# A change to a kernel

A Trainium2 kernel in Tile for eight cores. Each change is traced through the code before it is run; then its result is given, and at the end why.

## The inputs

From the reference program:

~~~python
D_MODEL = 1024
BATCH = 1
SEQ = 256
DEPTH = 2
GRID_W = 64
CTX_LEN = 256
N_MIXERS = 2
EPS = 1e-6
N_MOD = 6
M_HEADS = 8
M_DK = 64
M_DV = 128
M_CHUNK = 64
M_CONV = 3
M_F_BIAS = 3.5
H_HEADS = 8
H_DK = 128
H_DV = 128
H_CHUNK = 32
FFN_HIDDEN = 2816
N_EXPERTS = 8
TOP_K = 2
EXPERT_HIDDEN = 2816
F32 = jnp.float32
kernel_name = 'hybrid_mlstm_hgrn2_moe_dit'
_drawn_inputs = setup_float32
def setup_float32(seed: int = 0) -> dict:
    key = jax.random.key(0)
    keys = jax.random.split(key, 24)
    D = D_MODEL
    n_even = (DEPTH + 1) // 2
    n_odd = DEPTH // 2
    m_in = 2 * M_HEADS * M_DK + 2 * M_HEADS * M_DV + 4 * M_HEADS
    h_in = 3 * H_HEADS * H_DK + 2 * H_HEADS * H_DV
    def nrm(k, shape, scale):
        return jax.random.normal(k, shape, jnp.float32) * scale
    gate_offset = jnp.tile(jnp.array([0.0, M_F_BIAS, 0.0, M_F_BIAS], jnp.float32)[:, None], (1, M_HEADS))
    return {
        'x': nrm(keys[0], (BATCH, SEQ, D), 1.0),
        'c': nrm(keys[1], (BATCH, D), 1.0),
        'ctx': nrm(keys[2], (BATCH, CTX_LEN, D), 1.0),
        'c_ctx': nrm(keys[3], (D,), 1.0),
        'mod_w': nrm(keys[4], (DEPTH, D, N_MOD * D), 0.5 * D ** -0.5),
        'mod_b': nrm(keys[5], (DEPTH, N_MOD * D), 0.02),
        'norm_g': 1.0 + nrm(keys[6], (DEPTH, 4, D), 0.1),
        'm_w_in': nrm(keys[7], (n_even, D, m_in), D ** -0.5),
        'm_b_gate': gate_offset + nrm(keys[8], (n_even, 4, M_HEADS), 0.5),
        'm_w_conv': nrm(keys[9], (n_even, M_CONV, 2 * M_HEADS * M_DK), M_CONV ** -0.5),
        'm_g_head': 1.0 + nrm(keys[10], (n_even, M_HEADS * M_DV), 0.1),
        'm_w_out': nrm(keys[11], (n_even, M_HEADS * M_DV, D), (M_HEADS * M_DV) ** -0.5),
        'h_w_in': nrm(keys[12], (n_odd, D, h_in), D ** -0.5),
        'h_b_f': nrm(keys[13], (n_odd, 2, H_HEADS * H_DK), 0.1),
        'h_lb_raw': nrm(keys[14], (n_odd, 2, H_HEADS * H_DK), 1.0),
        'h_g_head': 1.0 + nrm(keys[15], (n_odd, H_HEADS * H_DV), 0.1),
        'h_w_out': nrm(keys[16], (n_odd, H_HEADS * H_DV, D), (H_HEADS * H_DV) ** -0.5),
        'f_w_gu': nrm(keys[17], (n_even, D, 2 * FFN_HIDDEN), D ** -0.5),
        'f_w_down': nrm(keys[18], (n_even, FFN_HIDDEN, D), FFN_HIDDEN ** -0.5),
        'e_w_router': nrm(keys[19], (n_odd, D, N_EXPERTS), D ** -0.5),
        'e_b_router': nrm(keys[20], (n_odd, N_EXPERTS), 0.01),
        'e_w_gu': nrm(keys[21], (n_odd, N_EXPERTS, D, 2 * EXPERT_HIDDEN), D ** -0.5),
        'e_w_down': nrm(keys[22], (n_odd, N_EXPERTS, EXPERT_HIDDEN, D), EXPERT_HIDDEN ** -0.5),
    }
def setup_float32(seed=0):
    import zlib
    import numpy as np
    out = dict(_drawn_inputs(seed))
    spreads = {}
    factors = {'h_b_f': 2.876, 'e_b_router': 8.0}
    for name, (base, spread) in spreads.items():
        noise = np.random.default_rng([zlib.crc32(name.encode()), seed]).standard_normal(out[name].shape)
        drawn = base * np.exp(spread * noise) if base else spread * noise
        out[name] = jnp.asarray(drawn.astype(out[name].dtype))
    for name, factor in factors.items():
        out[name] = (out[name] * factor).astype(out[name].dtype)
    return out
def setup_inputs():
    return {k: jnp.asarray(v).astype(jnp.bfloat16) for k, v in setup_float32(0).items()}
~~~

## The kernel

This version passes the check below. Parts that the changes do not touch are left out, as marked.

~~~python
import numpy as np
import ml_dtypes
import concourse.bass as bass
import concourse.tile as tile
from concourse import mybir
BF = mybir.dt.bfloat16
HF = mybir.dt.float16
F32 = mybir.dt.float32
U32 = mybir.dt.uint32
ACT = mybir.ActivationFunctionType
ALU = mybir.AluOpType
GROUPS = [list(range(8))]
ALL = ("core_a", "core_b", "hbm")
EPS = 1e-6
KMAP = list(range(8))
FAR = 4096.0
WN = (2, 1, 1)
CAP = 128
def input_shard_spec():
    return {
        "c": (None, ALL),
        "c_ctx": (ALL,),
# ... lines 23 to 47 left out
    c1 = np.concatenate([ident, cauf, caub, suff, sufb, ones, selh, selq], 1)
# ... lines 49 to 60 left out
        same = (sp // (2 * h)) == blk
# ... lines 62 to 67 left out
    def perm(m):
        return m[:, pos][:, :, pos]
# ... lines 70 to 76 left out
def kernel(tc, ins, outs, dbg=None):
    nc = tc.nc
    v, sc, gp, pe, sy = nc.vector, nc.scalar, nc.gpsimd, nc.tensor, nc.sync
# ... lines 80 to 86 left out
    def dump(name, ap):
        if dbg is not None and name in dbg:
            gp.dma_start(out=dbg[name][tuple(slice(None) for _ in ap.shape)], in_=ap)
    def bcast(ap_row, n):
        return ap_row.partition_broadcast(n)
    from contextlib import ExitStack
    es = ExitStack()
    W = es.enter_context(tc.sbuf_pool(name="W", bufs=1))
    egu = [None] * 8
    O_EARLY = 56320
    O_A = 90112
    parts = W.tile([17, 12288], HF, name="parts", offset=O_EARLY)
    X = W.tile([128, 4, 1024], BF, name="X", offset=O_EARLY + 24576)
    modw = W.tile([128, 2, 6144], BF, name="modw", offset=O_A)
    mwin = W.tile([128, 8, 416], BF, name="mwin", offset=O_A + 24576)
    mwout = W.tile([128, 8, 1024], BF, name="mwout", offset=O_A + 31232)
    class Arena:
        def __init__(self, base, size):
            self.cur, self.end = base, base + size
        def tile(self, shape, dt, name, at=None):
            n = int(np.prod(shape[1:])) * mybir.dt.size(dt)
            n = (n + 31) // 32 * 32
            off = self.cur if at is None else at
            if at is None:
                self.cur += n
            assert off + n <= self.end, (name, off + n, self.end)
            return W.tile(shape, dt, name=name, offset=off)
    K = es.enter_context(tc.sbuf_pool(name="K", bufs=1))
    C1 = K.tile([128, 896], BF, name="C1")
    C3 = K.tile([128, 512], F32, name="C3")
# ... lines 117 to 120 left out
    identf, pair2, quad, iota = [C3[:, i * 128:(i + 1) * 128] for i in range(4)]
    ps = es.enter_context(tc.psum_pool(name="ps", bufs=7))
    psx = es.enter_context(tc.psum_pool(name="psx", bufs=1))
    def bank(dt=F32, n=512):
        return ps.tile([128, n], dt, name="bank", tag="bank")
    def side_bank():
        return psx.tile([128, 512], F32, name="side", tag="side")
    LNEXP, SILU = "natural_log_exp_and_others", "silu_and_others"
    tab = {"load": None, "uses": []}
    def behind(inst, first):
        tc.add_manual_dep(inst.ins, first.ins.name, mybir.DependencyInfo(mybir.DependencyClass.NoSync, mybir.DependencyReason.DATA), reason="order")
    def table(name, *also):
        ld = sc.preload_act_table_set(name)
        for u in tab["uses"] + list(also) + ([tab["load"]] if tab["load"] else []):
            behind(ld, u)
        tab["load"], tab["uses"] = ld, []
    def act(out, in_, func, **kw):
        r = sc.activation(out=out, in_=in_, func=func, **kw)
        if func in (ACT.Exp, ACT.Ln, ACT.Silu, ACT.Tanh):
            behind(r, tab["load"])
            tab["uses"].append(r)
        return r
    def sigmoid(dst, src, tmp, first=None):
        a = act(tmp, src, ACT.Exp, scale=-1.0)
        if first is not None:
            behind(a, first)
        act(tmp, tmp, ACT.Ln, bias=1.0)
        act(dst, tmp, ACT.Exp, scale=-1.0)
    def keep_warm(n, *first, cols=512):
        b = side_bank()
        for _ in range(n):
            m = pe.matmul(b[:, 0:cols], lhsT=ident, rhs=C1[:, 0:cols], start=True, stop=True)
            for f in first:
                behind(m, f)
        return m
    def warm_on(ap, n=2):
        b = side_bank()
        for _ in range(n):
            pe.matmul(b[:], lhsT=ap[:, 0:128], rhs=ap, start=True, stop=True)
    def after(dma, ins):
        tc.add_manual_dep(dma.ins, ins.ins.name, mybir.DependencyInfo(mybir.DependencyClass.Sync, mybir.DependencyReason.DATA), reason="pace")
    silc = K.tile([128, 32], HF, name="silc")
    v.memset(silc[:], 0.0)
    epst = K.tile([128, 1], F32, name="epst")
    v.memset(epst[:], EPS)
    craw = K.tile([128, 2], BF, name="craw")
# ... lines 167 to 170 left out
    sc.dma_start(out=C1[:], in_=c1d[:, :])
# ... lines 172 to 176 left out
    gp.dma_start(out=parts[16:17, :], in_=ins["mod_b"].rearrange("a d -> (a d)").unsqueeze(0))
    ngr = K.tile([8, 1024], BF, name="ngr")
    sc.dma_start(out=ngr[:], in_=ins["norm_g"].rearrange("a b d -> (a b) d"))
    identh = K.tile([128, 128], HF, name="identh")
    v.tensor_copy(out=identh[:], in_=ident)
    gbias = K.tile([128, 1], BF, name="gbias")
    v.memset(gbias[:], 0.0)
    for i, g in enumerate((0, 2, 1, 3)):
        gp.dma_start(out=gbias[32 * i:32 * i + 1, :], in_=ins["m_b_gate"][0, g:g + 1, 0:1])
    wconv = K.tile([128, 3], BF, name="wconv")
    ghm = K.tile([128, 128], BF, name="ghm")
    ghh = K.tile([128, 128], BF, name="ghh")
    oneh = K.tile([128, 8], F32, name="oneh")
    hbf = K.tile([1, 256], BF, name="hbf")
    brt = K.tile([32, 8], BF, name="brt")
    wrt = K.tile([128, 8, 8], BF, name="wrt")
    res = K.tile([128, 8, 64], F32, name="res")
    resb = K.tile([64, 1024], BF, name="resb")
    gq = K.tile([128, 3, 256], BF, name="gq")
# ... lines 196 to 200 left out
        for (dst, src, n) in ((0, pid * 64, 64), (64, 512 + pid * 64, 64), (128, 1024 + pid * 128, 128), (256, 2048 + pid * 128, 128)):
            after(sy.dma_start(out=mwin[:, :, dst:dst + n], in_=win[:, :, bass.ds(src, n)]), gate)
        after(sy.dma_start(out=C3[:], in_=c3d[:, :]), gate)
        after(sy.dma_start(out=modw[:, 0, 2048:6144], in_=ins["mod_w"][0, :, 2048:6144]), gate)
        after(sy.dma_start(out=modw[:, 1, :], in_=ins["mod_w"][1]), gate)
        after(sy.dma_start(out=ghm[:], in_=bcast(ins["m_g_head"][0, :], 128)), gate)
        after(sy.dma_start(out=mwout[:], in_=ins["m_w_out"][0].rearrange("(k p) c -> p k c", p=128)), gate)
        after(sy.dma_start(out=resb[0:32, :], in_=ins["x"][0, bass.ds(pid * 32, 32), :]), gate)
        after(sy.dma_start(out=resb[32:64, :], in_=ins["ctx"][0, bass.ds(pid * 32, 32), :]), gate)
        for q in range(4):
            after(sy.dma_start(out=gq[q * 32:q * 32 + 32, :, :], in_=ins["norm_g"][1, 1:4, q * 256:q * 256 + 256].partition_broadcast(32)), gate)
    neghalf = K.tile([128, 4], F32, name="neghalf")
    v.memset(neghalf[:], -0.5)
    zeros = K.tile([128, 512], F32, name="zeros")
    v.memset(zeros[:], 0.0)
    onesf = K.tile([128, 128], F32, name="onesf")
    v.memset(onesf[:], 1.0)
    junk = K.tile([128, 1024], BF, name="junk")
    def allgather(dst, src, pat, **sizes):
        with tc.collective(replica_groups=GROUPS, shared_outs=[dst], sems=1) as cc:
            (r,) = cc.sems
            inc = cc.remote_dma_broadcast_einops(dst, src, remote_sem=r, repeat=pat, sizes=sizes or None)
            cc.wait_inc(r, inc, acquire=[dst])
    def alltoall(dst, src, pat, **sizes):
        with tc.collective(replica_groups=GROUPS, shared_outs=[dst], sems=1) as cc:
            (r,) = cc.sems
            inc = cc.remote_dma_broadcast_einops(dst, src, remote_sem=r, rearrange=pat, sizes=sizes or None)
            cc.wait_inc(r, inc, acquire=[dst])
    def pow_rstd(dst, src, n, scale):
        act(dst, src, ACT.Ln, scale=scale, bias=epst[0:dst.shape[0], :])
        act(dst, dst, ACT.Exp, scale=-0.5)
    sigc = K.tile([128, 2], F32, name="sigc")
    sigmoid(sigc[:], craw[:], sigc[:])
    silc_ins = v.tensor_tensor(out=silc[:, 0:2], in0=sigc[:], in1=craw[:], op=ALU.mult)
    pm0 = W.tile([128, 512], HF, name="pm0", offset=50176)
    pm1 = W.tile([128, 2560], HF, name="pm1", offset=51200)
    def mod_part(pm, c0, c1, copy=None):
        n = (c1 - c0) // 2048
        first = None
        for g in range(n):
            b = bank()
            for q in range(4):
                col = c0 + (g * 4 + q) * 512
                m = pe.matmul(b[32 * q:32 * q + 32, :], lhsT=silc[:], rhs=modw[:, col // 6144, col % 6144:col % 6144 + 512],
                              start=True, stop=True, tile_position=(0, 32 * q))
                first = first or m
            tab["pm_copy"] = (copy or sc.copy)(out=pm[:, g * 512:(g + 1) * 512], in_=b[:])
        with tc.collective(replica_groups=GROUPS, shared_outs=[parts[0:16, c0:c1]], sems=1) as cc:
            (r,) = cc.sems
            inc = 0
            dst = parts[0:16, c0:c1].rearrange("p (g q f) -> p g q f", q=4, f=512)
            for q in range(4):
                inc += cc.remote_dma_broadcast_einops(dst[:, :, q, :], pm[32 * q:32 * q + 2, :].rearrange("p (g f) -> p g f", f=512),
                                                      remote_sem=r, repeat="R p g f -> S (R p) g f")
            cc.wait_inc(r, inc, acquire=[parts[0:16, c0:c1]])
        return first
    mod_part(pm0, 0, 2048)
    dump("parts", parts[:])
    sel2 = C1[0:17, 768:832:32]
# ... lines 260 to 263 left out
    ngf = K.tile([128, 8, 8], F32, name="ngf")
# ... lines 265 to 267 left out
    def mod_mm(*args, **kw):
        m = pe.matmul(*args, **kw)
        if tab.get("pe_first"):
            behind(m, tab["pe_first"])
        return m
    mod_dve = []
    def mod_feat(*specs):
        b = side_bank()
        out = []
        for i, (layer, slab, kind, nidx) in enumerate(specs):
            for kk in range(8):
                c0 = layer * 6144 + slab * 1024 + kk * 128
                last_feat[0] = mod_mm(b[:, (i * 8 + kk) * 2:(i * 8 + kk) * 2 + 2], lhsT=parts[:, c0:c0 + 128], rhs=sel2, start=True, stop=True)
        for i, (layer, slab, kind, nidx) in enumerate(specs):
            t = K.tile([128, 8, 2], F32, name=f"mod{layer}{slab}")
            src = b[:, i * 16:i * 16 + 16].rearrange("p (a b) -> p a b", b=2)
            if kind == 0:
                m = v.tensor_copy(out=t[:], in_=src)
            else:
                m = v.scalar_tensor_tensor(out=t[:], in0=src, scalar=float(kind - 1), in1=ngf[:, :, nidx:nidx + 1].to_broadcast([128, 8, 2]), op0=ALU.add, op1=ALU.mult)
            mod_dve.append(m)
            last_sc[0] = m
            out.append(t)
        return out
# ... lines 292 to 294 left out
    A = Arena(0, 50176)
    junkv = A.tile([128, 1024], BF, name="junkv")
    uT = A.tile([128, 8, 512], HF, name="uT")
    ss = A.tile([128, 4], F32, name="ss")
    rs = A.tile([128, 4], F32, name="rs")
# ... lines 300 to 305 left out
    dgr = A.tile([128, 4, 128], HF, name="dgr")
    for i in range(4):
        behind(v.tensor_scalar(out=dgr[:, i], in0=ident, scalar1=rs[:, i:i + 1], scalar2=None, op0=ALU.mult), last_sc[0])
# ... lines 309 to 314 left out
        sc.activation(out=uT[:, kk, 0:256], in_=b[:, 0:256], func=ACT.Identity, scale=SC1[:, kk, 1:2], bias=SH1[:, kk, 1:2])
# ... lines 316 to 320 left out
    wg = A.tile([128, 8, 97], BF, name="wg")
# ... lines 322 to 326 left out
    gbf = A.tile([128, 1], F32, name="gbf")
    v.tensor_copy(out=gbf[:], in_=gbias[:])
    wcf = A.tile([128, 3], F32, name="wcf")
    v.tensor_copy(out=wcf[:], in_=wconv[:])
    G = bank()
    for kk in range(8):
        pe.matmul(G[0:97, :], lhsT=wg[:, KMAP[kk], :], rhs=uT[:, kk, :], start=(kk == 0), stop=(kk == 7))
    QK = bank()
# ... lines 335 to 343 left out
    gi = A.tile([33, 512], F32, name="gi")
    lf = A.tile([33, 512], F32, name="lf")
    ex = A.tile([33, 512], F32, name="ex")
    bb = A.tile([33, 512], F32, name="bb")
    mm = A.tile([33, 512], F32, name="mm")
    cc_ = A.tile([33, 512], F32, name="cc_")
    nat = A.tile([33, 512], F32, name="nat")
    def halves(ap, rev=False):
        a = ap.rearrange("p (s t) -> p s t", s=2)
        return a[:, :, ::-1] if rev else a
    for t_ in (ex, lf, gi):
        gp.memset(t_[:], 0.0)
    for d in range(2):
        row = slice(32 * d, 32 * d + 1)
        act(halves(ex[row, :]), halves(G[64 + 32 * d:65 + 32 * d, :], d), ACT.Abs, bias=gbf[64 + 32 * d:65 + 32 * d, :])
    for d in range(2):
        row = slice(32 * d, 32 * d + 1)
        lf1_ins = v.tensor_scalar(out=halves(lf[row, :]), in0=halves(G[64 + 32 * d:65 + 32 * d, :], d), scalar1=gbf[64 + 32 * d:65 + 32 * d, :], scalar2=0.0, op0=ALU.add, op1=ALU.min)
    act(ex[:], ex[:], ACT.Exp, scale=-1.0)
    ex_ln = act(ex[:], ex[:], ACT.Ln, bias=1.0)
    v.tensor_tensor(out=lf[:], in0=lf[:], in1=ex[:], op=ALU.subtract)
    for d in range(2):
        row = slice(32 * d, 32 * d + 1)
        gi_ins = sc.activation(out=halves(gi[row, :]), in_=halves(G[row, :], d), func=ACT.Identity, bias=gbf[row, :])
    bb_ins = v.tensor_tensor_scan(out=bb[:], data0=lf[:], data1=zeros[0:33, :], initial=0.0, op0=ALU.add, op1=ALU.add)
    v.tensor_tensor(out=cc_[:], in0=gi[:], in1=bb[:], op=ALU.subtract)
    cols = A.tile([128, 8, 2], F32, name="cols")
    def columns(src, x, pe_first=None, eng=None, cfirst=None):
        cb = [bank(), bank()]
        cp = (eng or sc.copy)(out=halves(nat[32:33, :]), in_=halves(src[32:33, :], True))
        for i in range(4):
            for d, t_ in ((0, src), (1, nat)):
                m = pe.matmul(cb[d][:, i:i + 1], lhsT=t_[32 * d:32 * d + 1, i * 128:(i + 1) * 128], rhs=identf[32 * d:32 * d + 1, 32 * d:32 * d + 1], start=True, stop=True)
                if pe_first is not None:
                    behind(m, pe_first)
        for d in range(2):
            c = v.tensor_copy(out=cols[:, x:x + 4, d], in_=cb[d][:, 0:4])
            if cfirst is not None:
                behind(c, cfirst)
        return cp
    mm_ins = v.tensor_tensor_scan(out=mm[:], data0=cc_[:], data1=zeros[0:33, :], initial=0.0, op0=ALU.max, op1=ALU.add)
    nat_ins = columns(cc_, 0, vo_last, cfirst=mm_ins)
    cv = A.tile([128, 512], F32, name="cv")
    qk = A.tile([128, 512], HF, name="qk")
    behind(v.tensor_scalar(out=cv[:], in0=QK[:], scalar1=wcf[:, 1:2], scalar2=None, op0=ALU.mult), lf1_ins)
    cv2 = cv[:].rearrange("p (s t) -> p s t", s=2)
    QK2 = QK[:].rearrange("p (s t) -> p s t", s=2)
    v.scalar_tensor_tensor(out=cv2[:, :, 1:256], in0=QK2[:, :, 0:255], scalar=wcf[:, 0:1], in1=cv2[:, :, 1:256], op0=ALU.mult, op1=ALU.add)
    behind(v.scalar_tensor_tensor(out=cv2[:, :, 0:255], in0=QK2[:, :, 1:256], scalar=wcf[:, 2:3], in1=cv2[:, :, 0:255], op0=ALU.mult, op1=ALU.add), bb_ins)
    Mb_ = []
    for d in range(2):
        m1 = bank()
        src = mm[0:1, :].rearrange("p (s t) -> p s t", s=2) if d == 0 else mm[32:33, :].rearrange("p (s t) -> p s t", s=2)[:, :, ::-1]
        m_gate = pe.matmul(m1[:].rearrange("p (s t) -> p s t", s=2), lhsT=onesf[32 * d:32 * d + 1, :], rhs=src, start=True, stop=True)
        Mb_.append(m1)
    sgq = A.tile([128, 512], F32, name="sgq")
    sigmoid(sgq[:], cv[:], sgq[:], gi_ins)
    v.tensor_tensor(out=qk[:], in0=cv[:], in1=sgq[:], op=ALU.mult)
    vt = A.tile([128, 4, 128], HF, name="vt")
    go = A.tile([128, 4, 128], F32, name="go")
    for i in range(0, 4, 2):
        b2 = vo[i // 2][:].rearrange("p (i f) -> p i f", i=2)
        sc.copy(out=vt[:, i:i + 2], in_=b2[:, :, 0:128])
        sc.copy(out=go[:, i:i + 2], in_=b2[:, :, 128:256])
    P = [A.tile([128, 4, 512], HF, name=f"P{d}") for d in range(2)]
    pm_first = mod_part(pm1, 2048, 12288)
    kb_ = bank()
    pe.matmul(kb_[0:64, :], lhsT=ident[:, 64:128], rhs=qk[:], start=True, stop=True)
    kT = A.tile([64, 512], HF, name="kT")
    v.tensor_scalar(out=kT[:], in0=kb_[0:64, :], scalar1=0.125, scalar2=None, op0=ALU.mult)
    flo = A.tile([128, 4, 2], F32, name="flo")
    offs = [[(0, slice(128, 512)), (1, slice(256, 512)), (2, slice(384, 512))],
            [(1, slice(0, 128)), (0, slice(256, 512)), (1, slice(256, 512)), (3, slice(256, 384))]]
    for d in range(2):
        for j, o in offs[d]:
            act(P[d][:, j, o], Mb_[d][:, o], ACT.Exp, scale=-1.0, bias=cols[:, j, d:d + 1])
        for j in range(4):
            last_mask = pe.matmul(Mb_[d][:, j * 128:(j + 1) * 128], lhsT=ident, rhs=caus[d], start=False, stop=(j == 3), skip_group_check=True)
    S = []
    for j in range(4):
        t0 = 0 if j < 2 else 256
        b = bank()
        pe.matmul(b[:, t0:512], lhsT=kT[:, j * 128:(j + 1) * 128], rhs=qk[0:64, t0:512], start=True, stop=True)
        S.append(b)
    for d in range(2):
        for j in range(4):
            o = slice(j * 128, j * 128 + 128)
            act(P[d][:, j, o], Mb_[d][:, o], ACT.Exp, scale=-1.0, bias=cols[:, j, d:d + 1])
        for j in range(4):
            if d == 0:
                rng = [slice(j * 128, 512)]
            else:
                rng = [[slice(0, 128), slice(256, 512)], [slice(0, 512)], [slice(256, 384)], [slice(256, 512)]][j]
            for o in rng:
                last_p = v.tensor_tensor(out=P[d][:, j, o], in0=S[j][:, o], in1=P[d][:, j, o], op=ALU.mult)
    gp.tensor_tensor(out=lf[:], in0=bb[:], in1=mm[:], op=ALU.add)
    columns(lf, 4, eng=gp.tensor_copy)
    sigmoid(go[:], go[:], go[:])
    act(flo[:], cols[:, 4:8, :], ACT.Exp, scale=-1.0)
    gg = A.tile([128, 4, 128], HF, name="gg")
    gp.tensor_tensor(out=gg[:], in0=go[:], in1=ghm[:].unsqueeze(1).to_broadcast([128, 4, 128]), op=ALU.mult)
    fgu = W.tile([128, 8, 704], BF, name="fgu", offset=O_A + 47616)
    fdn = W.tile([128, 3, 1024], BF, name="fdn", offset=O_A + 58880)
    hwin = W.tile([128, 8, 640], BF, name="hwin", offset=O_A + 65536)
    fg = ins["f_w_gu"][0].rearrange("(k p) c -> p k c", p=128)
    after(sy.dma_start(out=fgu[:, :, 0:352], in_=fg[:, :, bass.ds(pid * 352, 352)]), m_gate)
    after(sy.dma_start(out=fgu[:, :, 352:704], in_=fg[:, :, bass.ds(pid * 352 + 2816, 352)]), m_gate)
    after(sy.dma_start(out=fdn[:, 0:2, :], in_=ins["f_w_down"][0, 0:256, :].rearrange("(k p) c -> p k c", p=128)), m_gate)
    after(sy.dma_start(out=fdn[0:96, 2, :], in_=ins["f_w_down"][0, 256:352, :]), m_gate)
    after(sy.dma_start(out=ghh[:], in_=bcast(ins["h_g_head"][0, :], 128)), m_gate)
    after(sy.dma_start(out=oneh[:], in_=ohd[bass.ds(pid, 1), :].flatten().partition_broadcast(128)), m_gate)
    after(sy.dma_start(out=hbf[:], in_=ins["h_b_f"][0:1].rearrange("a d c -> a (d c)")), m_gate)
    after(sy.dma_start(out=brt[:], in_=bcast(ins["e_b_router"][0, :], 32)), m_gate)
    after(sy.dma_start(out=wrt[:], in_=ins["e_w_router"][0].rearrange("(k p) e -> p k e", p=128)), m_gate)
    hT = A.tile([128, 8, 64], HF, name="hT")
    den = A.tile([128, 4, 2], F32, name="den")
    hh = A.tile([128, 4, 128], F32, name="hh")
    hb = A.tile([128, 4, 128], HF, name="hb")
    hs = A.tile([128, 4], F32, name="hs")
    hr = A.tile([128, 4], F32, name="hr")
    hTb = [bank(HF, 512), bank(HF, 512)]
    nums = [bank(), bank()]
    denb = bank()
    for d in range(2):
        for t in range(4):
            num = nums[t // 2]
            srcs = [list(range(t + 1)), {0: [1, 0], 1: [1], 2: [1, 0, 3, 2], 3: [1, 0, 3]}[t]][d]
            c0 = (t % 2) * 256 + d * 128
            for n, j in enumerate(srcs):
                pe.matmul(denb[:, t * 2 + d:t * 2 + d + 1], lhsT=P[d][:, j, t * 128:(t + 1) * 128], rhs=ones[:, 0:1],
                          start=(n == 0), stop=(n == len(srcs) - 1))
                last_num = pe.matmul(num[:, c0:c0 + 128], lhsT=P[d][:, j, t * 128:(t + 1) * 128], rhs=vt[:, j, :],
                          start=(n == 0), stop=(n == len(srcs) - 1))
    tab["pe_first"] = last_num
    mod_dve.clear()
    GT0a, SH2, SC2 = mod_feat((0, 2, 1, 1), (0, 3, 0, 0), (0, 4, 2, 2))
    def mod_tok_quarter(*specs):
        bs = [bank() for _ in range((len(specs) + 1) // 2)]
        for i, (slab, gqi, plus_one) in enumerate(specs):
            for q in range(4):
                c0 = 6144 + slab * 1024 + q * 256
                last_feat[0] = mod_mm(bs[i // 2][q * 32:q * 32 + 32, (i % 2) * 256:(i % 2) * 256 + 256], lhsT=selh[:, 0:32], rhs=parts[:, c0:c0 + 256], start=True, stop=True, tile_position=(0, q * 32))
        out = []
        for i, (slab, gqi, plus_one) in enumerate(specs):
            src = bs[i // 2][:, (i % 2) * 256:(i % 2) * 256 + 256]
            g = K.tile([128, 256], F32, name=f"mq{slab}")
            if gqi is None:
                m = v.tensor_copy(out=g[:], in_=src)
            elif plus_one:
                m = v.scalar_tensor_tensor(out=g[:], in0=src, scalar=1.0, in1=gq[:, gqi, :], op0=ALU.add, op1=ALU.mult)
            else:
                m = v.tensor_tensor(out=g[:], in0=src, in1=gq[:, gqi, :], op=ALU.mult)
            behind(m, tab["u_last"])
            out.append(g)
        return out
    keep_warm(5, last_feat[0])
    tb = bank(BF)
    for kk in range(8):
        mod_mm(tb[:, kk * 64:kk * 64 + 64], lhsT=resb[:, kk * 128:kk * 128 + 128], rhs=ident[0:64, 0:64], is_transpose=True, start=True, stop=True)
    mod_dve.append(v.tensor_copy(out=res[:].rearrange("p a b -> p (a b)"), in_=tb[:]))
    sc.activation(out=den[:].rearrange("p a b -> p (a b)"), in_=denb[:, 0:8], func=ACT.Abs)
    v.tensor_tensor(out=den[:], in0=den[:], in1=flo[:], op=ALU.max)
    v.reciprocal(out=den[:], in_=den[:])
    for t in range(4):
        c0 = (t % 2) * 256
        num = nums[t // 2]
        sc.activation(out=hh[:, t], in_=num[:, c0:c0 + 128], func=ACT.Copy, scale=den[:, t, 0:1])
        v.scalar_tensor_tensor(out=hh[:, t], in0=num[:, c0 + 128:c0 + 256], scalar=den[:, t, 1:2], in1=hh[:, t], op0=ALU.mult, op1=ALU.add)
        if t < 2:
            sc.activation(out=junk[:, 0:128], in_=hh[:, t], func=ACT.Square, accum_out=hs[:, t:t + 1])
# ... lines 514 to 516 left out
    for t in range(4):
        (gp if t == 2 else v).tensor_tensor(out=hg[:, t], in0=hh[:, t], in1=gg[:, t], op=ALU.mult)
    pow_rstd(hr[:], hs[:], 4, 1.0 / 128)
    for t in range(4):
        hb_ins = (v.tensor_scalar(out=hb[:, t], in0=hg[:, t], scalar1=hr[:, t:t + 1], scalar2=None, op0=ALU.mult) if t % 2 else
                  sc.activation(out=hb[:, t], in_=hg[:, t], func=ACT.Copy, scale=hr[:, t:t + 1]))
        last_tr = pe.transpose(hTb[t // 2][:, (t % 2) * 128:(t % 2 + 1) * 128], hb[:, t], identh)
        if t % 2:
            v_last = hb_ins
    for m in mod_dve:
        behind(m, v_last)
    mod_dve.clear()
    sc.copy(out=hT[:, :, 32:64], in_=hTb[0][:, 0:256].rearrange("p (s j) -> p s j", s=8))
    v.tensor_copy(out=hT[:, :, 0:32], in_=hTb[1][:, 0:256].rearrange("p (s j) -> p s j", s=8))
    dump("cols", cols[:]); dump("hh", hh[:])
    hall = K.tile([128, 8, 64], HF, name="hall")
    keep_warm(4, last_tr)
    alltoall(hall[:], hT[:], "R p S f -> S p R f")
    st = K.tile([128, 8], F32, name="st")
    uTl = K.tile([128, 8, 64], HF, name="uTl")
    tmp = K.tile([128, 512], F32, name="tmp")
    sqt = K.tile([128, 512], BF, name="sqt")
    rT = K.tile([128, 64], F32, name="rT")
    def rms(src, n, mat):
        sc.activation(out=junk[:, 0:n], in_=src, func=ACT.Square, accum_out=st[:, 0:1])
        b = bank()
        pe.matmul(b[:, 0:1], lhsT=mat, rhs=st[:, 0:1], start=True, stop=True)
        pow_rstd(st[:, 1:2], b[:, 0:1], 1, 1.0)
        return st[:, 1:2]
    def residual(dst, y, gate, n, mat):
        r = rms(y, n, mat)
        v.scalar_tensor_tensor(out=tmp[:, 0:n], in0=y, scalar=r, in1=gate, op0=ALU.mult, op1=ALU.mult)
        v.tensor_tensor(out=dst, in0=dst, in1=tmp[:, 0:n], op=ALU.add)
    def rms_T(src, also=lambda: None):
        sc.activation(out=sqt[:], in_=src, func=ACT.Square)
        also()
        b = bank()
        for kk in range(8):
            rms_mm[0] = pe.matmul(b[:, 0:64], lhsT=ones, rhs=sqt[:, kk * 64:kk * 64 + 64], start=(kk == 0), stop=(kk == 7))
        pow_rstd(rT[:], b[:, 0:64], 64, 1.0 / 1024)
        return rT[:].unsqueeze(1).to_broadcast([128, 8, 64])
    rms_mm = [None]
    tok = lambda ap: ap.rearrange("p (k t) -> p k t", t=64)
# ... lines 560 to 562 left out
    def residual_T(y, gate):
        r = rms_T(y, lambda: v.tensor_tensor(out=grp(tmp[:]), in0=grp(y), in1=gbc(gate), op=ALU.mult))
        v.tensor_tensor(out=tok(tmp[:]), in0=tok(tmp[:]), in1=r, op=ALU.mult)
        v.tensor_tensor(out=resf, in0=resf, in1=tmp[:], op=ALU.add)
    def send_uT(SH, SC, dst):
        r = rms_T(resf)
        tab["pe_first"] = rms_mm[0]
        mod_dve.clear()
        v.tensor_tensor(out=grp(tmp[:]), in0=grp(resf), in1=gbc(SC), op=ALU.mult)
        with tc.collective(replica_groups=GROUPS, shared_outs=[d[:] for d in dst], sems=2) as cc:
# ... lines 573 to 584 left out
            for h in range(2):
                cc.wait_inc(cc.sems[h], incs[h], acquire=[dst[h][:]])
    y = bank()
    yfirst = None
# ... lines 589 to 594 left out
        after(sy.dma_start(out=hwin[:, :, i * 128:(i + 1) * 128], in_=hw[:, :, bass.ds(pid * 128 + base, 128)]), yfirst)
    residual_T(y[:], GT0a)
    dump("res1", resf)
    B = Arena(0, 56320)
    U2 = [B.tile([128, 8, 4, 64], HF, name=f"U2{h}") for h in range(2)]
# ... lines 600 to 606 left out
    aT = B.tile([128, 3, 512], HF, name="aT")
    ffn_first = None
    sg = B.tile([128, 3, 512], HF, name="sg")
# ... lines 610 to 620 left out
    Yp = [B.tile([128, 8, 4, 64], HF, name=f"Yp{h}") for h in range(2)]
    D = [B.tile([128, 8, 256], HF, name=f"D{h}") for h in range(2)]
# ... lines 623 to 641 left out
    U3 = [W.tile([128, 8, 4, 64], HF, name=f"U3{h}", offset=O_A + 4096 * h) for h in range(2)]
    send_uT(SH3, SC3, U3)
    resq = K.tile([128, 256], F32, name="resq")
# ... lines 645 to 651 left out
    C2 = W.tile([128, 4096], BF, name="C2", offset=O_A + 75776)
    after(sy.dma_start(out=C2[:], in_=c2d[:, :]), ffn_first)
    def load_egu(k, gate, parts_=1):
        egu[k] = W.tile([128, 5632], BF, name=f"egu{k}", offset=11264 * k)
        n = 5632 // parts_
        for i in range(parts_):
            g = gate[i] if isinstance(gate, tuple) else gate
            after(sy.dma_start(out=egu[k][:, i * n:(i + 1) * n], in_=ins["e_w_gu"][0, 0, k * 128:(k + 1) * 128, i * n:(i + 1) * n]), g)
# ... lines 660 to 665 left out
    wrf = K.tile([128, 8, 8], F32, name="wrf")
    gp.tensor_copy(out=wrf[:], in_=wrt[:])
    cb = bank()
    for kk in range(8):
        cb_last = mod_mm(cb[0:32, 0:8], lhsT=SH4[:, kk, 0:1].to_broadcast([128, 32]), rhs=wrf[:, kk, :], start=(kk == 0), stop=(kk == 7))
    cbr = K.tile([32, 8], F32, name="cbr")
    v.tensor_tensor(out=cbr[:], in0=cb[0:32, 0:8], in1=brt[:], op=ALU.add)
    nfar = K.tile([128, 128], BF, name="nfar")
    gp.tensor_scalar(out=nfar[:], in0=ident, scalar1=-FAR, scalar2=None, op0=ALU.mult)
    pid8 = K.tile([128, 8], F32, name="pid8")
    pidf = K.tile([128, 1], F32, name="pidf")
    gp.tensor_tensor(out=pid8[:], in0=oneh[:], in1=iota[:, 0:8], op=ALU.mult)
    v.tensor_reduce(out=pidf[:], in_=pid8[:], axis=mybir.AxisListType.X, op=ALU.add)
    v.tensor_scalar(out=pidf[:], in0=pidf[:], scalar1=FAR, scalar2=None, op0=ALU.add)
    HP = Arena(O_A + 47616, 8192)
    H = Arena(O_A + 55808, 8192)
    H2 = Arena(O_A + 25600, 5632)
    Us = [W.tile([128, 8, 128], HF, name=f"Us{i}", offset=O_A + 8192 + 2048 * i) for i in range(4)]
    keep_warm(12, tq_last)
    for h in range(2):
        for i, eng in ((2, v.tensor_copy), (3, sc.copy), (0, v.tensor_copy), (1, gp.tensor_copy)):
            src = U3[h][:, 4 * i:4 * i + 4, :, 32:64] if i < 2 else U3[h][:, i - 2::2, :, 0:32]
            u3_first = eng(out=Us[i][:, 4 * h:4 * h + 4].rearrange("p k (s l) -> p k s l", l=32), in_=src.rearrange("p s k l -> p k s l"))
    hwout = W.tile([128, 8, 1024], BF, name="hwout", offset=O_A + 31232)
    after(sy.dma_start(out=hwout[:], in_=ins["h_w_out"][0].rearrange("(k p) c -> p k c", p=128)), u3_first)
    for k in (1, 2, 3, 4):
        load_egu(k, u3_first)
    vh = H.tile([128, 4, 128], HF, name="vh")
    gh = H.tile([128, 2, 128], F32, name="gh")
    lfb = H.tile([128, 4, 256], HF, name="lfb")
    nlk = H.tile([128, 2, 256], HF, name="nlk")
    ktm = H.tile([128, 2, 256], HF, name="ktm")
    qT = H.tile([128, 2, 128], HF, name="qT")
    ggh = H.tile([128, 2, 128], F32, name="ggh")
    kTh = H2.tile([128, 2, 2, 128], HF, name="kTh")
    nident = K.tile([128, 128], BF, name="nident")
    gp.tensor_scalar(out=nident[:], in0=ident, scalar1=-1.0, scalar2=None, op0=ALU.mult)
    exs = [K.tile([128, 256], F32, name=f"exs{i}") for i in range(2)]
    exs.append(W.tile([128, 256], F32, name="exs2", offset=O_A + 64000))
    exs.append(exs[0])
    def proj_mm(i):
        b = bank()
        n = 384 if i < 2 else 512
        for kk in range(8):
            pe.matmul(b[:, 0:n], lhsT=Us[i][:, kk], rhs=hwin[:, kk, 0:n], start=(kk == 0), stop=False, skip_group_check=True)
        pe.matmul(b[:, 0:256], lhsT=C1[0:1, 640:768], rhs=hbf[:], start=False, stop=True, skip_group_check=True)
        return b
    def proj_act(i, b):
        ex = exs[(2, 1, 0, 1)[i]]
        act(ex[:], b[:, 0:256], ACT.Abs)
        act(ex[:], ex[:], ACT.Exp, scale=-1.0)
        act(ex[:], ex[:], ACT.Ln, bias=1.0)
        v.scalar_tensor_tensor(out=lfb[:, i], in0=b[:, 0:256], scalar=0.0, in1=ex[:], op0=ALU.min, op1=ALU.subtract)
        if i < 2:
            v.scalar_tensor_tensor(out=nlk[:, i], in0=b[:, 0:256], scalar=0.0, in1=ex[:], op0=ALU.max, op1=ALU.add)
            sc.copy(out=vh[:, i], in_=b[:, 256:384])
            return
        v.scalar_tensor_tensor(out=ex[:], in0=b[:, 0:256], scalar=0.0, in1=ex[:], op0=ALU.max, op1=ALU.add)
        act(ktm[:, i - 2], ex[:], ACT.Exp, scale=-1.0)
    qb = [None]
    def proj_q(i):
        if i == 0:
            qb[0] = bank()
        for kk in range(8):
            pe.matmul(qb[0][:, i * 128:(i + 1) * 128], lhsT=hwin[:, kk, 512:640], rhs=Us[2 + i][:, kk], start=(kk == 0), stop=(kk == 7))
    E = [[None, None], [None, None]]
    QE = [[None, None], [None, None]]
    KE = [[None, None], [None, None]]
    O_Q = {(0, 0): O_A + 12288, (1, 0): O_A + 14336}
    def transpose_k(i):
        kTb = bank(HF, 512)
        for d in range(2):
            pe.transpose(kTb[:, d * 128:(d + 1) * 128], ktm[:, i, d * 128:(d + 1) * 128], identh)
        v.tensor_copy(out=kTh[:, i].rearrange("p b c -> p (b c)"), in_=kTb[:, 0:256])
    def levels(d, i):
        e = W.tile([128, 9, 128], HF, name=f"e{d}{i}", offset=O_A + 16384 + 2304 * (2 * d + i))
        ef = e[:].rearrange("p a b -> p (a b)")
        lhs = lfb[:, 2 + i, d * 128:(d + 1) * 128]
        for c0, c1 in ((0, 512), (512, 1024), (1024, 1152))[:3 if i == d else 2]:
            b = bank()
            pe.matmul(b[:, 0:c1 - c0], lhsT=lhs, rhs=Mc[d][:, c0:c1], start=True, stop=True)
            act(ef[:, c0:c1], b[:, 0:c1 - c0], ACT.Exp)
        E[d][i] = e
    def level_qk(d, i):
        e = E[d][i]
        n = 8 if i == d else 7
        qe = W.tile([128, 8, 128], HF, name=f"qe{d}{i}", offset=O_Q[(d, i)]) if (d, i) in O_Q else K.tile([128, 8, 128], HF, name=f"qe{d}{i}")
        ke = W.tile([128, 8, 128], HF, name=f"kE{d}{i}", offset=O_A + 2048 * (2 * d + i))
        v.tensor_tensor(out=qe[:], in0=e[:, 0:8], in1=qT[:, i].unsqueeze(1).to_broadcast([128, 8, 128]), op=ALU.mult)
        v.tensor_tensor(out=ke[:, 0:n], in0=e[:, 1:1 + n], in1=kTh[:, i, d].unsqueeze(1).to_broadcast([128, n, 128]), op=ALU.mult)
        QE[d][i], KE[d][i] = qe, ke
        warm_on(qe[:, 0:4].rearrange("p a b -> p (a b)"), WN[0])
        warm_on(ke[:, 0:4].rearrange("p a b -> p (a b)"), WN[1])
    Pm = [[None, None], [None, None]]
    def scores(d, i):
        p = HP.tile([128, 7, 128], HF, name=f"p{d}{i}")
        b1, b2 = bank(), bank()
# ... lines 763 to 774 left out
    def vg(i, b):
        sc.copy(out=vh[:, 2 + i], in_=b[:, 256:384])
        act(gh[:, i], b[:, 384:512], ACT.Exp, scale=-1.0)
# ... lines 778 to 783 left out
    sc.copy(out=qT[:], in_=qb[0][:, 0:256].rearrange("p (i f) -> p i f", i=2))
# ... lines 785 to 802 left out
    dgP = H2.tile([128, 2, 128], HF, name="dgP")
# ... lines 804 to 810 left out
    Px = H2.tile([128, 2, 128], HF, name="Px")
    for d in range(2):
        first, second = (0, 1) if d == 0 else (1, 0)
        pe.matmul(xb[:, d * 128:(d + 1) * 128], lhsT=KE[d][first][:, 7], rhs=QE[d][second][:, 0], start=True, stop=True)
    for d in range(2):
        sc.copy(out=Px[:, d], in_=xb[:, d * 128:(d + 1) * 128])
    St = []
    for d in range(2):
# ... lines 819 to 827 left out
        ke = H2.tile([128, 256], HF, name=f"ke{d}")
        act(ke[:], b[:, 0:256], ACT.Exp)
        b2 = bank()
        pe.matmul(b2[:, 0:128], lhsT=ke[:, 0:128], rhs=vh[:, near, :], start=True, stop=False)
        pe.matmul(b2[:, 0:128], lhsT=ke[:, 128:256], rhs=vh[:, far, :], start=False, stop=True)
        s_ = H2.tile([128, 2, 128], HF, name=f"s_{d}")
        first = 0 if d == 0 else 1
        last = 127 if d == 0 else 0
        sc.copy(out=s_[:, 0], in_=b2[:, 0:128])
        elast = K.tile([128, 1], F32, name=f"elast{d}")
        sc.copy(out=elast[:], in_=E[d][first][:, 0, last:last + 1])
        sc.activation(out=s_[:, 1], in_=b2[:, 0:128], func=ACT.Copy, scale=elast[:])
# ... lines 840 to 843 left out
    gp.tensor_tensor(out=ggh[:], in0=gh[:], in1=ghh[:].unsqueeze(1).to_broadcast([128, 2, 128]), op=ALU.mult)
    hq = H2.tile([128, 2, 128], HF, name="hq")
    ho = K.tile([128, 2, 128], F32, name="ho")
    hs1 = K.tile([128, 2], F32, name="hs1")
    hr1 = K.tile([128, 2], F32, name="hr1")
    hT1 = K.tile([128, 8, 32], HF, name="hT1")
# ... lines 850 to 863 left out
        sc.activation(out=junk[:, 0:128], in_=ob[:, 0:128], func=ACT.Square, accum_out=hs1[:, i:i + 1])
# ... lines 865 to 871 left out
    hall1 = K.tile([128, 8, 32], HF, name="hall1")
    keep_warm(6, hq_tr, cols=256)
# ... lines 874 to 879 left out
    F = Arena(O_A + 45056, 38912)
    u2f = F.tile([128, 256], F32, name="u2f")
    u2b = F.tile([128, 256], HF, name="u2b")
    sc.activation(out=junk[:, 0:256], in_=y[:, 0:256], func=ACT.Square, accum_out=st[:, 0:1])
# ... lines 884 to 889 left out
    sc.activation(out=junk[:, 0:256], in_=resq[:], func=ACT.Square, accum_out=st[:, 2:3])
# ... lines 891 to 893 left out
    u2t = F.tile([128, 2, 128], F32, name="u2t")
# ... lines 895 to 903 left out
    O_TT = F.cur
    T = F.tile([128, 8, 256], HF, name="T")
    v.scalar_tensor_tensor(out=u2b[:], in0=u2f[:], scalar=st[:, 3:4], in1=msh2[:], op0=ALU.mult, op1=ALU.add)
    cw = F.tile([128, 2, 4], F32, name="cw")
    lg = F.tile([32, 8], F32, name="lg")
    pk = F.tile([32, 16], F32, name="pk")
    ix = F.tile([32, 8], U32, name="ix")
# ... lines 911 to 920 left out
    eq = F.tile([128, 2, 2], F32, name="eq")
    meb = F.tile([128, 2], BF, name="meb")
# ... lines 923 to 932 left out
    pos = F.tile([128, 4], F32, name="pos")
    Gs = F.tile([128, 2, 128], HF, name="Gs")
    Gw = F.tile([128, 2, 128], HF, name="Gw")
    GT = F.tile([128, 2, 128], HF, name="GT")
    GTv = F.tile([128, 2, 128], HF, name="GTv")
    ug = F.tile([128, 8, 128], HF, name="ug")
# ... lines 939 to 942 left out
    cnt_i = F.tile([1, 1], mybir.dt.int32, name="cnt_i")
    v.tensor_copy(out=cnt_i[:], in_=pb[0:1, 4:5])
    edn = W.tile([128, 22, 1024], BF, name="edn", offset=O_A)
    for c in range(0, 22, 11):
        after(sy.dma_start(out=edn[:, c:c + 11], in_=ins["e_w_down"][0, 0, c * 128:(c + 11) * 128, :].rearrange("(k p) c -> p k c", p=128)), gs_ins)
    wt = F.tile([128, 3, 2], F32, name="wt")
    we = F.tile([128, 2], F32, name="we")
    wl = lambda i: wt[:, i].unsqueeze(2)
    gp.tensor_tensor(out=wl(0), in0=cw[:, :, 3:4], in1=cw[:, :, 2:3], op=ALU.subtract)
# ... lines 952 to 955 left out
    gp.tensor_tensor(out=wt[:, 2], in0=wt[:, 0], in1=wt[:, 1], op=ALU.mult)
    gp.tensor_tensor(out=wl(1), in0=wl(1), in1=eq[:, :, 0:1], op=ALU.mult)
    gp.tensor_tensor(out=wl(2), in0=wl(2), in1=eq[:, :, 1:2], op=ALU.mult)
    gp.tensor_tensor(out=we[:], in0=wt[:, 1], in1=wt[:, 2], op=ALU.add)
    CUT = (0, 3, 4)
    Yq = [F.tile([128, CUT[h + 1] - CUT[h], 2, 256], HF, name=f"Yq{h}") for h in range(2)]
    Yv = F.tile([128, 4, 2, 256], HF, name="Yv")
    gp.memset(Yv[:], 0.0)
    sls = [F.tile([128, 512], HF, name=f"sl{i}") for i in range(2)]
    ahv = F.tile([128, 22, 128], HF, name="ahv")
    av = F.tile([128, 1408], HF, name="av")
    O_AH = F.cur
    ah = F.tile([128, 22, 128], HF, name="ah")
    ye = F.tile([128, 1024], HF, name="ye")
    def gather():
        gb = [bank(), bank()]
        for k in range(8):
            for a in range(2):
                pe.matmul(gb[k // 4][:, (k % 4) * 128:(k % 4 + 1) * 128], lhsT=T[:, (k // 2) * 2 + a, (k % 2) * 128:(k % 2 + 1) * 128], rhs=Gs[:, a], start=(a == 0), stop=(a == 1))
        sc.copy(out=ug[:, 0:4].rearrange("p a b -> p (a b)"), in_=gb[0][:])
        v.tensor_copy(out=ug[:, 4:8].rearrange("p a b -> p (a b)"), in_=gb[1][:])
    def scatter_rows(dst):
        gtb = bank(HF, 512)
        gp.tensor_tensor(out=Gw[:], in0=Gs[:], in1=cols2(we[:]), op=ALU.mult)
        for a in range(2):
            pe.transpose(gtb[:, a * 128:(a + 1) * 128], Gw[:, a], identh)
        v.tensor_copy(out=dst[:].rearrange("p a b -> p (a b)"), in_=gtb[:, 0:256])
    def gate_up(ah):
        for m0 in range(0, 22, 4):
            nm_ = min(4, 22 - m0)
            b1, b2 = bank(), bank()
            for m in range(m0, m0 + nm_):
                for (b, off) in ((b1, 0), (b2, 2816)):
                    for k in range(8):
                        pe.matmul(b[:, (m - m0) * 128:(m - m0 + 1) * 128], lhsT=egu[k][:, off + m * 128:off + (m + 1) * 128], rhs=ug[:, k], start=(k == 0), stop=(k == 7))
            n = nm_ * 128
            sl = sls[(m0 // 4) % 2]
            act(sl[:, 0:n], b1[:, 0:n], ACT.Silu)
            v.tensor_tensor(out=ah[:, m0:m0 + nm_].rearrange("p a b -> p (a b)"), in0=sl[:, 0:n], in1=b2[:, 0:n], op=ALU.mult)
# ... lines 995 to 1045 left out
    D1 = [F.tile([128, 2 * (CUT[h + 1] - CUT[h]), 256], HF, name=f"D1{h}", at=O_TT + 3072 * h) for h in range(2)]
# ... lines 1047 to 1059 left out
        sc.activation(out=junk[o, 0:256], in_=yh[o, 0:256], func=ACT.Square, accum_out=st[o, 4:5])
# ... lines 1061 to 1064 left out
    fo = F.tile([128, 256], BF, name="fo", at=O_AH)
    v.scalar_tensor_tensor(out=fo[:], in0=tmp[:, 0:256], scalar=st[:, 5:6], in1=resq[:], op0=ALU.mult, op1=ALU.add)
    fin = [F.tile([128, 8, 256], BF, name=f"fin{h}", at=O_AH + 512 + 4096 * h) for h in range(2)]
# ... lines 1068 to 1078 left out
~~~

## The check

Each version is built for the chip and then run in the instruction-level simulator with its race detector on. The run must end, and the outputs must be finite and agree with the reference within bounds. A version can fail by a data race, a semaphore race, a deadlock, NaN or inf, wrong values, a read of memory that it has not written, or a refusal by the build. The simulator fills memory that was never written with NaN and refuses most reads of bytes that still belong to an earlier tile. Tile gives a tile its slot at its first write; tiles of one tag take their slots in the order in which the code first writes them, while other ready work may be reordered; a deadlock over slots is found when the kernel is built.

## Change 1, to the kernel above

~~~diff
--- before.py
+++ after.py
@@ -233,18 +233,21 @@
     sigmoid(sigc[:], craw[:], sigc[:])
     silc_ins = v.tensor_tensor(out=silc[:, 0:2], in0=sigc[:], in1=craw[:], op=ALU.mult)
     pm0 = W.tile([128, 512], HF, name="pm0", offset=50176)
-    pm1 = W.tile([128, 2560], HF, name="pm1", offset=51200)
-    def mod_part(pm, c0, c1, copy=None):
+    pm1 = W.tile([128, 1024], HF, name="pm1", offset=51200)
+    pm2 = W.tile([128, 1536], HF, name="pm2", offset=53248)
+    def mod_part(pm, c0, c1, pe_first=None, copy_first=None):
         n = (c1 - c0) // 2048
-        first = None
         for g in range(n):
             b = bank()
             for q in range(4):
                 col = c0 + (g * 4 + q) * 512
                 m = pe.matmul(b[32 * q:32 * q + 32, :], lhsT=silc[:], rhs=modw[:, col // 6144, col % 6144:col % 6144 + 512],
                               start=True, stop=True, tile_position=(0, 32 * q))
-                first = first or m
-            tab["pm_copy"] = (copy or sc.copy)(out=pm[:, g * 512:(g + 1) * 512], in_=b[:])
+                if pe_first is not None:
+                    behind(m, pe_first)
+            tab["pm_copy"] = sc.copy(out=pm[:, g * 512:(g + 1) * 512], in_=b[:])
+            if copy_first is not None:
+                behind(tab["pm_copy"], copy_first)
         with tc.collective(replica_groups=GROUPS, shared_outs=[parts[0:16, c0:c1]], sems=1) as cc:
             (r,) = cc.sems
             inc = 0
@@ -253,7 +256,7 @@
                 inc += cc.remote_dma_broadcast_einops(dst[:, :, q, :], pm[32 * q:32 * q + 2, :].rearrange("p (g f) -> p g f", f=512),
                                                       remote_sem=r, repeat="R p g f -> S (R p) g f")
             cc.wait_inc(r, inc, acquire=[parts[0:16, c0:c1]])
-        return first
+        return m
     mod_part(pm0, 0, 2048)
     dump("parts", parts[:])
     sel2 = C1[0:17, 768:832:32]
@@ -368,8 +371,8 @@
     bb_ins = v.tensor_tensor_scan(out=bb[:], data0=lf[:], data1=zeros[0:33, :], initial=0.0, op0=ALU.add, op1=ALU.add)
     v.tensor_tensor(out=cc_[:], in0=gi[:], in1=bb[:], op=ALU.subtract)
     cols = A.tile([128, 8, 2], F32, name="cols")
-    def columns(src, x, pe_first=None, eng=None, cfirst=None):
-        cb = [bank(), bank()]
+    def columns(src, x, pe_first=None, eng=None, cfirst=None, dst=None):
+        cb = dst or [bank(), bank()]
         cp = (eng or sc.copy)(out=halves(nat[32:33, :]), in_=halves(src[32:33, :], True))
         for i in range(4):
             for d, t_ in ((0, src), (1, nat)):
@@ -404,9 +407,9 @@
     for i in range(0, 4, 2):
         b2 = vo[i // 2][:].rearrange("p (i f) -> p i f", i=2)
         sc.copy(out=vt[:, i:i + 2], in_=b2[:, :, 0:128])
-        sc.copy(out=go[:, i:i + 2], in_=b2[:, :, 128:256])
+        go_copy = sc.copy(out=go[:, i:i + 2], in_=b2[:, :, 128:256])
+    mod_part(pm1, 2048, 6144, vo_last, go_copy)
     P = [A.tile([128, 4, 512], HF, name=f"P{d}") for d in range(2)]
-    pm_first = mod_part(pm1, 2048, 12288)
     kb_ = bank()
     pe.matmul(kb_[0:64, :], lhsT=ident[:, 64:128], rhs=qk[:], start=True, stop=True)
     kT = A.tile([64, 512], HF, name="kT")
@@ -422,23 +425,26 @@
     S = []
     for j in range(4):
         t0 = 0 if j < 2 else 256
-        b = bank()
-        pe.matmul(b[:, t0:512], lhsT=kT[:, j * 128:(j + 1) * 128], rhs=qk[0:64, t0:512], start=True, stop=True)
-        S.append(b)
+        if j < 3:
+            b = bank()
+        o = slice(0, 256) if j == 2 else slice(t0, 512)
+        last_s = pe.matmul(b[:, o], lhsT=kT[:, j * 128:(j + 1) * 128], rhs=qk[0:64, t0:512], start=True, stop=True)
+        S.append((b, -256 if j == 2 else 0))
     for d in range(2):
         for j in range(4):
             o = slice(j * 128, j * 128 + 128)
-            act(P[d][:, j, o], Mb_[d][:, o], ACT.Exp, scale=-1.0, bias=cols[:, j, d:d + 1])
+            last_e = act(P[d][:, j, o], Mb_[d][:, o], ACT.Exp, scale=-1.0, bias=cols[:, j, d:d + 1])
         for j in range(4):
             if d == 0:
                 rng = [slice(j * 128, 512)]
             else:
                 rng = [[slice(0, 128), slice(256, 512)], [slice(0, 512)], [slice(256, 384)], [slice(256, 512)]][j]
             for o in rng:
-                last_p = v.tensor_tensor(out=P[d][:, j, o], in0=S[j][:, o], in1=P[d][:, j, o], op=ALU.mult)
+                last_p = v.tensor_tensor(out=P[d][:, j, o], in0=S[j][0][:, o.start + S[j][1]:o.stop + S[j][1]], in1=P[d][:, j, o], op=ALU.mult)
     gp.tensor_tensor(out=lf[:], in0=bb[:], in1=mm[:], op=ALU.add)
-    columns(lf, 4, eng=gp.tensor_copy)
-    sigmoid(go[:], go[:], go[:])
+    aux = side_bank()
+    columns(lf, 4, last_mask, eng=gp.tensor_copy, cfirst=last_p, dst=[aux[:, 0:4], aux[:, 4:8]])
+    sigmoid(go[:], go[:], go[:], last_e)
     act(flo[:], cols[:, 4:8, :], ACT.Exp, scale=-1.0)
     gg = A.tile([128, 4, 128], HF, name="gg")
     gp.tensor_tensor(out=gg[:], in0=go[:], in1=ghm[:].unsqueeze(1).to_broadcast([128, 4, 128]), op=ALU.mult)
@@ -461,9 +467,8 @@
     hb = A.tile([128, 4, 128], HF, name="hb")
     hs = A.tile([128, 4], F32, name="hs")
     hr = A.tile([128, 4], F32, name="hr")
-    hTb = [bank(HF, 512), bank(HF, 512)]
     nums = [bank(), bank()]
-    denb = bank()
+    denb = aux[:, 8:16]
     for d in range(2):
         for t in range(4):
             num = nums[t // 2]
@@ -475,6 +480,7 @@
                 last_num = pe.matmul(num[:, c0:c0 + 128], lhsT=P[d][:, j, t * 128:(t + 1) * 128], rhs=vt[:, j, :],
                           start=(n == 0), stop=(n == len(srcs) - 1))
     tab["pe_first"] = last_num
+    hTb = [bank(HF, 512), bank(HF, 512)]
     mod_dve.clear()
     GT0a, SH2, SC2 = mod_feat((0, 2, 1, 1), (0, 3, 0, 0), (0, 4, 2, 2))
     def mod_tok_quarter(*specs):
@@ -523,15 +529,18 @@
         last_tr = pe.transpose(hTb[t // 2][:, (t % 2) * 128:(t % 2 + 1) * 128], hb[:, t], identh)
         if t % 2:
             v_last = hb_ins
+        else:
+            a_last = hb_ins
     for m in mod_dve:
         behind(m, v_last)
     mod_dve.clear()
-    sc.copy(out=hT[:, :, 32:64], in_=hTb[0][:, 0:256].rearrange("p (s j) -> p s j", s=8))
+    hT_copy = sc.copy(out=hT[:, :, 32:64], in_=hTb[0][:, 0:256].rearrange("p (s j) -> p s j", s=8))
     v.tensor_copy(out=hT[:, :, 0:32], in_=hTb[1][:, 0:256].rearrange("p (s j) -> p s j", s=8))
     dump("cols", cols[:]); dump("hh", hh[:])
     hall = K.tile([128, 8, 64], HF, name="hall")
-    keep_warm(4, last_tr)
     alltoall(hall[:], hT[:], "R p S f -> S p R f")
+    pm2_last = mod_part(pm2, 6144, 12288, last_tr, hT_copy)
+    keep_warm(4, pm2_last)
     st = K.tile([128, 8], F32, name="st")
     uTl = K.tile([128, 8, 64], HF, name="uTl")
     tmp = K.tile([128, 512], F32, name="tmp")
~~~

### Trace

1. The hunks, in the diff's order.
- `pm1` shrinks to [128,1024] fp16 at 51200; a new `pm2` [128,1536] fp16 sits at 53248; `mod_part` loses `copy`, gains `pe_first` and `copy_first`.
- `mod_part` returns its last matmul rather than its first.
- `columns` takes `dst`, which replaces its two fresh "bank" tiles.
- `mod_part(pm1, 2048, 6144, vo_last, go_copy)` moves ahead of `P` and covers 2 groups rather than 5.
- The score banks `S` go from four to three; j=2 and j=3 share one.
- `aux = side_bank()` receives the second `columns` call (columns 0:4 and 4:8), and `sigmoid(go…)` gets an order behind `last_e`.
- `denb` becomes `aux[:, 8:16]`; `hTb` is created after the numerators.
- `mod_part(pm2, 6144, 12288, last_tr, hT_copy)` runs after `alltoall`; `keep_warm(4, pm2_last)` follows it.

2. Staging space. `pm1` takes 2048 bytes, 51200 to 53248; `pm2` takes 3072 bytes, 53248 to 56320, which is exactly `O_EARLY`, where `parts` begins. Arena A ends at 50176 and `pm0` occupies 50176 to 51200. There is no overlap among them. `egu[4]`, at 45056 to 56320, covers these bytes later, but it is a new tile over the same addresses, so Tile's releases make its writer follow the pm sends.

3. Loops of the new `mod_part` calls. pm1: (6144-2048)/2048 = 2 groups, columns 2048..6143, copies to `pm[:, 0:512]` and `pm[:, 512:1024]`. pm2: 3 groups; the first column 6144 gives `modw[:, 1, 0:512]`, the last gives 6144+11*512 = 11776, `modw[:, 1, 5632:6144]`. The copies end at 1536. The destination split with q=4 and f=512 gives g=2 and g=3, matching the sources. Closed.

4. Are `parts` bytes read before they arrive? After `last_num` the printed call is `mod_feat((0, 2, …), (0, 3, …), (0, 4, …))`, columns 2048 to 5119, all in pm1's gather. Layer 1 starts at 6144 and is in pm2's gather. Printed code before that gather only defines `mod_tok_quarter`, without calling it. The calls that read layer 1 are in left-out lines; nothing printed places one early. A left-out use of `pm_first` likewise cannot be judged.

5. Score sharing. j=0 and j=1 write `b[:, 0:512]` of their own banks. j=2 takes a new bank and writes 0:256 from `qk[0:64, 256:512]`; j=3 keeps that bank and writes 256:512. Readers: j=2, d=0 has 256:512 shifted by -256 to 0:256; j=2, d=1 has 256:384 shifted to 0:128; j=3 reads 384:512 and 256:512 unshifted. All lie inside what was written. The j=3 `start=True` clears bits but not data, as the Trainium skill's PSUM page states, and nothing accumulates here. Both use kT partitions 0 to 63, so they have the same row position. Closed.

6. Slots. Around the scores the "bank" tag has two `Mb_`, `kb_`, three S and the pm1 banks as they drain, with 7 slots. pm1's copies wait for `go_copy`, which reads `vo`; neither `vo` nor `go` needs a pm bank. Later the tag holds nums 2, `tb` 1 and hTb 2, five in all. `tb`'s reader is put behind `v_last`, an hb scaling on DVE, which needs no slot that `tb` blocks. No cycle follows.

7. The side slot, bufs=1. `aux` is live until `sc.activation(out=den…, in_=denb[:, 0:8])`. `mod_feat` next asks for a side bank, so its matmuls wait for that activation. The activation needs `denb` matmuls alone, which need `P`; `flo` needs `cols[:, 4:8]` from aux columns 0:8. The `keep_warm(5…)` bank waits for the `mod_feat` readers behind `v_last`, which comes from den, hh and hr, with no side bank. The chain is straight. No deadlock.

8. Denominator groups in `aux`. Could a `columns` matmul with `start=True` fall between the members of a denb group and clear its bits? The code writes all eight `columns` matmuls first. Their readers, `v.tensor_copy(out=cols[:, x:x + 4, d], in_=cb[d][:, 0:4])`, are on DVE in the same bank, and Tile serializes a same-bank pair of two engines. So denb's writes follow the copies. Within denb, groups run one after another, and a later start leaves earlier data alone. Closed.

9. The `columns` matmuls themselves. The lines are `for d, t_ in ((0, src), (1, nat))` and `pe.matmul(cb[d][:, i:i + 1], lhsT=t_[32 * d:32 * d + 1, i * 128:(i + 1) * 128], rhs=identf[32 * d:32 * d + 1, …])`. For i=0: d=0 has K=1 at partition 0, so row position 0, and writes aux column 0 on 128 partitions. d=1 has K=1 at partition 32, so row position 32, and writes aux column 4 on the same 128 partitions. i=1 repeats with columns 1 and 5; i=3 ends with columns 3 and 7. The eight issues alternate row 0, row 32.

10. Which bank did each use before? `cb = [bank(), bank()]` gave d=0 one tile and d=1 another, and two live tiles never share a bank. With `dst=[aux[:, 0:4], aux[:, 4:8]]`, both lie in one 2 KiB bank, in all four quadrants. Is there anything between the d=0 and the d=1 matmul to separate them in time? `behind(m, pe_first)` is a NoSync order on `last_mask`, and gives no wait between the two. Both are on the PE queue, so Tile adds queue order only.

11. Does queue order suffice? The Trainium skill's PSUM page states that different row tiles cannot access one PSUM bank at the same time, and that software must synchronize them. The TensorE page states that matmuls on distinct row groups run concurrently, starting about 4 ns apart. In-order start and finish therefore does not keep their writes apart. On the chip such short outputs are described as giving silently wrong sums. That the columns are disjoint does not help, because the conflict is per bank and quadrant. The first `columns(cc_, 0, …)` call passes no `dst` and stays safe.

12. Remaining places. `hTb` first writes are the transposes, after `tb`, with no new need. `hT_copy` is on ScalarE and precedes the pm2 copies. pm2's four q positions share a bank but differ in column tile, at row position 0 with K=128, which is allowed. `a_last` is not used in printed lines.

13. Weighing. Step 10's pair can be issued back to back once both row inputs are ready, and `halves(nat[32:33…])` is complete before d=1 of i=0, so from i=1 on nothing holds any of them. It is the only fault found, a PSUM bank conflict between two TensorE writes from row tiles 0 and 32 into `aux`. The remaining doubt is whether the detector counts one-column writes of this sort. The forecast is a failure as a race on the PSUM bank.

Verdict before the run: it fails with a data race (chance of passing: 14 in 100).

### Result

The version failed with a data race.

~~~text
concourse.bass_interp.WorkerRaceCondition: Worker process crashed during simulation: 1 (exit code 1), 2 (exit code 1), 4 (exit code 1), 5 (exit code 1), 6 (exit code 1), 7 (exit code 1), 8 (exit code 1)
Worker 1 raised bass_rust.PsumBankConflict: PSUM bank conflict (core 0): PE WRITE(side_489) and the earlier PE WRITE(side_489) both use PSUM bank 7, partitions 0-31, and nothing orders them: the earlier instruction is PE instruction #269 and engine PE is only synchronized with PE instructions through #244. PSUM collision: two Tensor Engine matmuls from different row tiles (stationary operands at SBUF partitions 0 and 32, tiling mode 32x128) write the same PSUM bank quadrant (partitions 0-127 and 0-127) without ordering. The PE array runs different row tiles of one tiling mode concurrently; on  [cut]
Prior Instruction I-491 :  PE Matmult wait:S[Pool_88]>=10 out=[dt.float32@side_489_set:[[512, 128], [1, 1]]] in=[dt.float32@C3_113_set:[[512, 1], [1, 1]], dt.float32@lf_368_set:[[512, 1], [1, 128]]] start_tensor_calc=True stop_tensor_calc=True tile_size=(32, 128) tile_position=(0, 0)  layer=timed_kernel
Current Instruction I-492 :  PE Matmult wait:S[Pool_88]>=11 out=[dt.float32@side_489_set+4:[[512, 128], [1, 1]]] in=[dt.float32@C3_113_set+16416:[[512, 1], [1, 1]], dt.float32@nat_373_set+16384:[[512, 1], [1, 128]]] start_tensor_calc=True stop_tensor_calc=True tile_size=(32, 128) tile_position=(32, 0)  layer=timed_kernel
Prior Instruction Traceback:
File "kernel.py", line 446, in kernel
columns(lf, 4, last_mask, eng=gp.tensor_copy, cfirst=last_p, dst=[aux[:, 0:4], aux[:, 4:8]])
File "kernel.py", line 379, in columns
m = pe.matmul(cb[d][:, i:i + 1], lhsT=t_[32 * d:32 * d + 1, i * 128:(i + 1) * 128], rhs=identf[32 * d:32 * d + 1, 32 * d:32 * d + 1], start=True, stop=True)
~~~

## Trying a fix

Steps 9 to 11 of the trace already found this fault. `I-491` is the `lf` matmul at tile position (0, 0), and `I-492` is the `nat` matmul at (32, 0). Both write `side_489` in bank 7. A repair must put the two row tiles in different banks.

~~~diff
--- before.py
+++ after.py
@@ -444,5 +444,5 @@
     gp.tensor_tensor(out=lf[:], in0=bb[:], in1=mm[:], op=ALU.add)
     aux = side_bank()
-    columns(lf, 4, last_mask, eng=gp.tensor_copy, cfirst=last_p, dst=[aux[:, 0:4], aux[:, 4:8]])
+    columns(lf, 4, last_mask, eng=gp.tensor_copy, cfirst=last_p, dst=[aux[:, 0:4], bank()])
     sigmoid(go[:], go[:], go[:], last_e)
     act(flo[:], cols[:, 4:8, :], ACT.Exp, scale=-1.0)
~~~

The row-32 writes leave `aux` for their own bank; `denb` still follows the row-0 columns through their DVE copy. The new tile joins two `Mb_` and three score banks, six of seven slots. `nums` may wait for a release, but the exponentials and products that release those banks need neither `nums` nor this tile, so no cycle is expected. The doubt is a later fault, such as one in the split gather, that this stop hid. Chance of passing: 80 in 100.

The patched version passed the check.

The run confirms that the reported conflict is gone and no later fault shows in the simulator; the patched version was not run on a chip. The patch cures the fault. It gives up part of the packing: one "bank" slot, where the code before the change took two. "A repair must put the two row tiles in different banks" is too strong: a real wait between the writes would also separate them.

## Why change 1 failed

The deciding rule comes from the Trainium skill's PSUM page: different row tiles may not write one bank quadrant at the same time, and software must separate them. Before the change, `cb = [bank(), bank()]` protected these lines, since two live tiles never share a bank. On a chip, the same page reports silently wrong sums measured at 1-2 columns per matmul, and these write one. This kernel on a chip: not run.

The trace in hindsight. The forecast was right; steps 9 to 11 decided it.

Step 13 leaves the pair of i=0 open, and the reported pair is i=0. The wait of its d=1 matmul for the copy into `nat` gives no separation, since it orders the Pool copy and not the d=0 matmul: the d=0 matmul waits on `Pool_88` at 10 and the d=1 matmul at 11.

The result settles the doubt whether one-column writes are counted: they are. The patched version's pass supports the closures on slots, score offsets and `denb` in the simulator. Step 4 rested on left-out lines for the layer 1 reads.

To carry over. When matmul outputs that had a PSUM tile each are packed into one bank, compare the start partitions of their stationary operands: different row tiles of one tiling mode that write the same quadrant need separate banks, a real wait or an explicit drain, however disjoint their columns.
